# A change to a kernel

A Trainium2 kernel in raw Bass. Each change is traced through the code before it is run; then its result is given, and at the end why.

## The inputs

From the reference program:

~~~python
D_MODEL = 1024
BATCH = 1
SEQ = 1024
DEPTH = 1
GRID_W = 64
CTX_LEN = 256
HEAD_DIM = 64
ATTN_WIDTH = D_MODEL // 2
N_Q_HEADS = ATTN_WIDTH // HEAD_DIM
N_KV_HEADS = N_Q_HEADS // 4
Q_PER_KV = N_Q_HEADS // N_KV_HEADS
KV_WIDTH = N_KV_HEADS * HEAD_DIM
WINDOW = 128
BLOCK = 128
ROPE_BASE = 10000.0
RWKV_WIDTH = D_MODEL // 2
RWKV_HEAD_DIM = 64
RWKV_HEADS = RWKV_WIDTH // RWKV_HEAD_DIM
DECAY_LORA = 32
ICLR_LORA = 32
GATE_LORA = 96
RWKV_IN_WIDTH = 3 * RWKV_WIDTH + DECAY_LORA + ICLR_LORA + GATE_LORA
SHORT_CONV = 3
N_BRANCHES = 2
IN_WIDTH = ATTN_WIDTH + 2 * KV_WIDTH + RWKV_IN_WIDTH + N_BRANCHES * D_MODEL
D_FF = 4 * D_MODEL
N_MOD = 6
NORM_EPS = 1e-6
LNX_EPS = 1e-5 * RWKV_HEAD_DIM
IN_SPLITS = [ATTN_WIDTH, ATTN_WIDTH + KV_WIDTH, ATTN_WIDTH + 2 * KV_WIDTH,
             ATTN_WIDTH + 2 * KV_WIDTH + RWKV_IN_WIDTH]
DEPTH_2 = 2
SGU_HEADS = 4
SGU_HEAD_DIM = 64
SGU_W = SGU_HEADS * SGU_HEAD_DIM
CHUNK = 128
FNET_GROUPS = 4
FNET_GROUP_DIM = 64
V_DIM = 128
def setup_inputs(seed=0):
    out = dict(first_inputs(seed))
    for name, value in second_inputs(seed + 1).items():
        if name != "x":
            out[name + "_2"] = value
    return out
def setup_inputs(seed=0):
    import zlib
    import numpy as np
    out = dict(_drawn_inputs(seed))
    spreads = {}
    factors = {'ctx': 4.329,
     'norm1_g': 3.337,
     'sink': 64.0,
     'decay_w0': 3.139,
     'decay_w2': 3.361,
     'k_k': 8.0,
     'k_a': 2.74,
     'lnx_w': 8.0,
     'lnx_b': 8.0,
     'ctx_2': 7.539,
     'c_ctx_2': 3.0,
     'b_ada_2': 4.355,
     'sgu_norm_2': 8.0,
     'b_sgu_2': 8.0,
     'q_lora_norm_2': 8.0,
     'kv_lora_norm_2': 8.0,
     'q_norm_2': 8.0,
     'k_norm_2': 8.0}
    for name, (base, spread) in spreads.items():
        noise = np.random.default_rng([zlib.crc32(name.encode()), seed]).standard_normal(out[name].shape)
        drawn = base * np.exp(spread * noise) if base else spread * noise
        out[name] = jnp.asarray(drawn.astype(out[name].dtype))
    for name, factor in factors.items():
        out[name] = (out[name] * factor).astype(out[name].dtype)
    return out
~~~

## The kernel

This version passes the check below. Parts that the changes do not touch are left out, as marked.

~~~python
from contextlib import ExitStack
import numpy as np
import concourse.bass as bass
from concourse import mybir
F32 = mybir.dt.float32
I32 = mybir.dt.int32
U32 = mybir.dt.uint32
F32R = mybir.dt.float32r
ALU = mybir.AluOpType
ACT = mybir.ActivationFunctionType
AX = mybir.AxisListType
P = 128
D = 1024
KT = D // P
L = 1024
C = 256
T = L + C
CHUNKS = [(0, 512), (512, 512), (1024, 256)]
LAT = CHUNKS[:2]
HD = 64
NQ = 8
WQ, WKV, WRW = 512, 128, 1696
EPS = 1e-6
# ... lines 24 to 26 left out
    def __init__(self, nc, name):
        self.nc, self.name, self.sems, self.stack = nc, name, [], ExitStack()
# ... lines 29 to 31 left out
    def sb(self, name, shape, dt=F32, side="left"):
        return self.stack.enter_context(self.nc.sbuf_tensor(f"{self.name}_{name}", shape, dt, side=side))
    def ps(self, name, shape, dt=F32):
        return self.stack.enter_context(self.nc.psum_tensor(f"{self.name}_{name}", shape, dt))
    def sem(self, name):
        self.sems.append(self.nc.alloc_semaphore(name=f"{self.name}_{name}"))
        return self.sems[-1]
# ... lines 39 to 45 left out
class Chain:
    def __init__(self, eng, sem, i=None, per=0):
        self.eng, self.sem, self.i, self.per, self.n = eng, sem, i, per, 0
# ... lines 49 to 56 left out
class WeightsAhead:
    def __init__(self, nc, name, kt):
        self.nc, self.stack = nc, ExitStack()
        self.raw, self.hi, self.lo = (self.stack.enter_context(nc.sbuf_tensor(name + x, [P, kt, P], dt, side=RIGHT))[:]
                                      for x, dt in (("_w", F32), ("_hi", F32R), ("_lo", F32R)))
        self.sems = [nc.alloc_semaphore(name=name + x) for x in ("_full", "_hi_done", "_split_done")]
        self.full, self.hi_done, self.split_done = self.sems
        self.parts = 0
# ... lines 65 to 69 left out
    def split(self, pool):
# ... lines 71 to 77 left out
class SplitWeights:
    def __init__(self, nc, s, kt, ps_full, uses, ahead=None):
        self.nc, self.ps_full, self.uses = nc, ps_full, uses
        n = 2 if ahead is None else 1
        self.both = [s.sb(x, [P, n, kt, P], dt) for x, dt in (("w", F32), ("w_hi", F32R), ("w_lo", F32R))]
        self.raw, self.hi, self.lo = ([x[:, b] for b in range(n)] for x in self.both)
        self.passed = s.sem("w_passed")
        self.full, self.hi_done, self.split_done = (s.slots(x, n) for x in ("w_full", "w_hi", "w_split"))
        if ahead is not None:
            ahead.join(s)
            for x, y in ((self.raw, ahead.raw), (self.hi, ahead.hi), (self.lo, ahead.lo), (self.full, ahead.full),
                         (self.hi_done, ahead.hi_done), (self.split_done, ahead.split_done)):
                x.insert(0, y)
# ... lines 91 to 93 left out
    def split(self, pool, b, ordinal, full=None):
        nc = self.nc
        pool.wait_ge(self.full[b], ordinal * 16 + 16 if full is None else full)
        pool.wait_ge(self.ps_full[b], ordinal * self.uses)
# ... lines 98 to 109 left out
    def multiply(self, pe, b, ordinal, rhs, kt, spans, ps, rows=P, ready=None, norm=None):
        pe.wait_ge(self.split_done[b], ordinal + 1)
        for c, (t0, n) in enumerate(spans):
            for k in range(kt):
                if ready is not None:
                    pe.wait_ge(ready, c * kt + k + 1)
# ... lines 116 to 124 stand in the diff
            if ks[0]:
                pe.wait_ge(ready, value)
            for c, (t0, n) in enumerate(spans):
# ... lines 128 to 131 left out
        mm.then_inc(self.ps_full[b], 1)
class Modulation:
    W = 512
    BLOCK = 4 * W
    ALL = 6 * D // BLOCK
    def __init__(self, nc, s, ident, conds, w_ada, b_ada, mod, banks, ring=None, part=(0, ALL)):
        self.first, self.BLOCKS = part[0], part[1] - part[0]
        self.LOADS = self.BLOCKS * KT
        self.nc, self.ident, self.conds, self.w_ada, self.b_ada = nc, ident, conds, w_ada, b_ada
# ... lines 141 to 181 left out
    def multiply(self, pe, e):
        if e == 0:
            pe.wait_ge(self.silu_done, 1)
        b, k = e // KT, e % KT
        pe.wait_ge(self.w_full[e % self.ring], 16 * (e // self.ring + 1))
        for q in range(4):
            mm = self.nc.tensor.matmul(self.banks[b][32 * q:32 * q + 32, :], self.silu_sb[:, k],
                                       self.w[e % self.ring][:, q * self.W:(q + 1) * self.W], start=(k == 0),
                                       stop=(k == KT - 1), tile_position=(0, 32 * q))
        mm.then_inc(self.w_used[e % self.ring], 1)
# ... lines 192 to 207 left out
def first_norm(nc, name, ident, x, ctx, g_vec, conds, w_ada, b_ada, mod, h, room, y):
    TT = T // P
    tiles = [(k, t0, n) for t0, n in CHUNKS for k in range(KT)]
    NU = len(tiles)
    RING = 6
    with Stage(nc, name) as s:
# ... lines 214 to 218 left out
        g_rows, g, gain = s.sb("g_rows", [KT, P]), s.sb("g", [P, KT]), s.sb("gain", [P, 2, KT])
        sq, rs, diag = s.sb("sq", [P, D]), s.sb("rs", [P, TT]), s.sb("diag", [P, TT, P])
# ... lines 221 to 223 left out
        g_loaded, row_loaded = s.sem("g"), s.slots("row", TT)
        squared, mean_done, rooted, inv_done, diag_done = (s.sem("squared"), s.sem("mean"), s.sem("rooted"),
                                                           s.sem("inv"), s.sem("diag"))
        gained, turned, whole_done, hi_done = s.sem("gained"), s.sem("turned"), s.sem("whole"), s.sem("hi")
        lo_done = s.slots("lo")
        biased, g_turned, g_read = s.sem("biased"), s.sem("g_turned"), s.sem("g_read")
        own = [[u for u in range(NU) if (u % 3 == 0) == (e == 0)] for e in range(2)]
# ... lines 231 to 236 left out
        with nc.Block() as block:
# ... lines 238 to 292 left out
            def _(dve):
# ... lines 294 to 308 left out
                for n in range(2):
                    last = nc.vector.scalar_tensor_tensor(gain[:, n], col(mod, 1, n), 1.0, g[:], ALU.add, ALU.mult)
                last.then_inc(gained, 1)
                dve.wait_ge(gained, 1)
                for u, (k, t0, n) in enumerate(tiles):
                    j = 0 if t0 < L else 1
                    dve.wait_ge(turned, u + 1)
                    if u >= 4:
                        e = 0 if u - 4 in own[0] else 1
                        dve.wait_ge(lo_done[e], own[e].index(u - 4) + 1)
# ... lines 319 to 324 left out
                for b in range(1, m.BLOCKS):
                    m.read_out(dve, b)
# ... lines 327 to 345 stand in the diff
    def source(self, m, p):
        n, c0, w = self.spans[m]
        return self.groups[n][0][:, 2 * p:2 * p + 2, c0:c0 + w]
    def load(self, sp):
# ... lines 350 to 394 stand in the diff
        _, t0, _, dst, shift, _ = self.groups[n]
        t, q = slice(t0 + c0, t0 + c0 + w), m * self.PAIRS + p
        act.wait_ge(self.gain_done, len(self.groups))
        act.wait_ge(self.scaled, q + 1)
        for j in range(2):
            k, x = 2 * p + j, self.work[q % 2][:, j, 0:w]
            if self.split:
                self.nc.scalar.activation(dst[0][:, k, t], x, ACT.Identity, bias=shift[:, k:k + 1]
                                          ).then_inc(self.hi_done, 1)
# ... lines 404 to 429 stand in the diff
            self.nc.vector.memset(self.g[:], 1.0).then_inc(self.g_set, 1)
            dve.wait_ge(self.g_set, 1)
        for n, gr in enumerate(self.groups):
            if gr[5] is None:
                self.nc.vector.tensor_copy(self.gain[:, n], self.g[:]).then_inc(self.gain_done, 1)
# ... lines 435 to 444 stand in the diff
            n, c0, w = self.spans[m]
            t = slice(self.groups[n][1] + c0, self.groups[n][1] + c0 + w)
            hi, lo = self.groups[n][3]
            shift = self.groups[n][4]
            for j in range(2):
                k, u = 2 * p + j, 2 * q + j
                dve.wait_ge(self.hi_done, u + 1)
# ... lines 452 to 489 stand in the diff
        self.rows = rooms
        assert len(self.rows) == 8
        self.tiles = [(k, t0, n) for t0, n in CHUNKS for k in range(KT)]
        self.loaded, self.turned, self.x_done = s.slots("row", T // P), s.sem("row_turned"), s.sem("x")
# ... lines 494 to 498 left out
    def turn(self, pe):
        for u, (k, t0, n) in enumerate(self.tiles):
            if u >= 4:
                pe.wait_ge(self.x_done, u - 3)
            for i in range(n // P):
# ... lines 504 to 506 left out
                tr = self.nc.tensor.transpose(self.banks[u % 4][:, i * P:(i + 1) * P],
# ... lines 508 to 514 stand in the diff
            g = 0 if t0 < L else 1
            x, c0 = self.norm.groups[g][0], t0 - g * L
            own = x[:, k, c0:c0 + n]
            dve.wait_ge(self.turned, u + 1)
            self.nc.vector.scalar_tensor_tensor(own, self.banks[u % 4][:, 0:n], self.gates[g][:, k:k + 1], own,
                                                ALU.mult, ALU.add).then_inc(self.x_done, 1)
# ... lines 521 to 528 stand in the diff
            @block.sync
            def _(sp):
# ... lines 531 to 535 left out
                side.load_small(pool)
                side.load(pool)
# ... lines 538 to 551 stand in the diff
            def _(act):
                side.silu(act)
                norm.activate(act)
# ... lines 555 to 564 left out
def add_store(nc, name, ident, xT, acc, gate, out):
    TT = L // P
    with Stage(nc, name) as s:
        rows, res = s.sb("rows", [P, TT, D]), s.sb("res", [P, 4, D])
        gate_row = s.sb("gate_row", [P, D])
        pg, ps = s.ps("pg", [P, D]), s.ps("ps", [P, 3, D])
        row_loaded, gated, gate_ready, turned = (s.slots("row", TT), s.slots("gated"), s.sem("gate_ready"),
                                                 s.sem("turned"))
        spread, done, stored = s.sem("spread"), s.sem("done"), s.slots("stored", 4)
# ... lines 574 to 627 left out
def project_qkv(nc, name, cst, ident, h, w_in, qT, kT, v, spare, ahead):
    NT = 6
# ... lines 630 to 634 left out
        ps = s.ps("ps", [P, 3, 512])
# ... lines 636 to 719 left out
        ps = s.ps("ps", [P, 2, 2, 512])
        ps_full, ps_free, stored = s.slots("ps_full"), s.slots("ps_free"), s.slots("stored")
# ... lines 722 to 764 left out
        ps = s.ps("ps", [P, 2, 3, 512])
        cw_loaded, zeroed, tail_conv = s.sem("cw"), s.sem("zeroed"), s.sem("tail")
        ps_full, ps_free, conv_done = s.slots("ps_full"), s.slots("ps_free"), s.slots("conv")
# ... lines 768 to 868 left out
        rest, total = (s.sb(x, [P, 4, 2]) for x in ("rest", "total"))
# ... lines 870 to 872 left out
        loaded, ready, s_full, max_done, sums = (s.sem("loaded"), s.sem("ready"), s.sem("s_full"), s.sem("max"),
                                                 s.slots("sums"))
        t_done, rested, copied_a, copied_v, pv_done = (s.slots("t_done"), s.sem("rested"), s.sem("copied_a"),
                                                       s.sem("copied_v"), s.sem("pv"))
        side_done = s.sem("side")
# ... lines 878 to 1043 left out
    first = [m * TT + t0 // P for m, t0, _ in units]
# ... lines 1045 to 1047 left out
        sq, rs = s.sb("sq", [P, 3, 512]), s.sb("rs", [P, 4 * TT, 2])
        hg, gout = s.sb("hg", [96, L]), s.sb("gout", [P, 2, L])
        ss, bc, pg = s.ps("ss", [P, 4 * TT, 2]), s.ps("bc", [P, 3, 512]), s.ps("pg", [P, 2, 2, 512])
        loaded, scaled, squared, summed, picked = (s.sem("loaded"), s.sem("scaled"), s.sem("squared"),
                                                   s.sem("summed"), s.sem("picked"))
        clamped, rooted, inv_done, spread, keys_done = (s.sem("clamped"), s.sem("rooted"), s.sem("inv"),
                                                        s.sem("spread"), s.sem("keys"))
# ... lines 1055 to 1138 left out
    def __init__(self, names, late=(), since=0):
        self.late = names
        self.names, self.since = [x for x in names if x not in late], since
# ... lines 1142 to 1152 left out
    PE = Order([("gb",), ("gk",), ("tb",), ("tv",), ("m0",)] + [(x, lv) for lv in range(1, LEVELS) for x in "tx"] +
               [(x, c) for c in cs for x in ("rhs", "u", "y", "s")], [("y", c) for c in cs], CT)
# ... lines 1155 to 1161 left out
    AHEAD = (2, 3)
# ... lines 1163 to 1477 left out
        S = s.sb("S", [P, 2, 4, RCH])
# ... lines 1479 to 1533 left out
        sq, bon, a = s.sb("sq", [P, 2, 512]), s.sb("bon", [P, 2, 512]), s.sb("a", [P, 2, 512])
        th, yn = s.sb("th", [P, 2, 2, 512]), s.sb("yn", [P, 2, 512])
        pick, rs = s.sb("pick", [P, 2]), s.sb("rs", [P, 4 * NU, 2])
        pm, pb, pa = s.ps("pm", [P, 512]), s.ps("pb", [P, 512]), s.ps("pa", [P, 2, 512])
        ss = s.ps("ss", [P, 4 * NU, 2])
        vec_loaded, loaded, zeroed, g_loaded, vec_done = (s.sem("vec_loaded"), s.sem("loaded"), s.sem("zeroed"),
                                                          s.slots("g_loaded", 4), s.sem("vec"))
        vec_turned, vec_read = s.sem("vec_turned"), s.sem("vec_read")
        a_done, mean_done, bon_sum, picked = s.sem("a"), s.sem("mean"), s.sem("bon_sum"), s.sem("picked")
        tanh_done, added, affine, squared, summed = (s.sem("tanh"), s.sem("added"), s.sem("affine"), s.sem("squared"),
                                                     s.sem("summed"))
        centred, bon_done, bonus, eps_done, rooted, inv_done = (s.sem("centred"), s.sem("bon"), s.sem("bonus"),
                                                                s.sem("eps"), s.sem("rooted"), s.sem("inv"))
        spread, mixed, done = s.sem("spread"), s.sem("mixed"), s.sem("done")
# ... lines 1548 to 1550 left out
        side = beside(s, [px[:, b] for b in range(3)])
        bc = [pm[:], pb[:], pa[:, 0], pa[:, 1]]
# ... lines 1553 to 1594 left out
                def sums(q):
                    pe.wait_ge(bon_done, q + 1)
                    if q:
                        pe.wait_ge(bonus, q)
                    nc.tensor.matmul(pb[:], ones64[:], bon[:, q % 2], start=True, stop=True).then_inc(bon_sum, 1)
                    pe.wait_ge(squared, q + 1)
                    for c in range(4):
                        mm = nc.tensor.matmul(ss[:, 4 * q + c], sq[:, q % 2, c * P:(c + 1) * P], pick[:], start=True,
                                              stop=True)
                    mm.then_inc(summed, 1)
# ... lines 1605 to 1713 left out
        ps = s.ps("ps", [P, 2, len(spans), 512])
        ps_full, ps_free = s.slots("ps_full"), s.slots("ps_free")
        hi_done, lo_done = s.sem("hi_done"), s.sem("lo_done")
# ... lines 1717 to 1757 left out
def columns_of(w, kt=None):
    return lambda m: by_tiles(w)[:, :, bass.ds(m * P, P)]
def flat(ap):
    return ap.rearrange("p a t -> p (a t)")
# ... lines 1762 to 1770 left out
    def __init__(self, nc, name, dram, mats):
        self.stack, self.dram, self.mats = ExitStack(), dram, mats
        self.room = self.stack.enter_context(nc.sbuf_tensor(name, [P, 4, L], F32, side=RIGHT))
        self.w = self.stack.enter_context(nc.sbuf_tensor(name + "_w", [P, 2, 4, P], F32, side=RIGHT))
        self.loaded = nc.alloc_semaphore(name=name + "_loaded")
# ... lines 1776 to 1779 left out
def merge_branches(nc, name, ident, ya, yr, mats, gates_dram, out, x, xT, ahead, source):
# ... lines 1781 to 1783 left out
    with Stage(nc, name) as s:
# ... lines 1785 to 1788 left out
        ps = s.ps("ps", [P, 2, 4, 512])
# ... lines 1790 to 1792 left out
        ps_full, weighed, added, x_read = s.sem("ps_full"), s.sem("weighed"), s.sem("added"), s.sem("x_read")
# ... lines 1794 to 1801 left out
        with nc.Block() as block:
# ... lines 1803 to 1873 left out
            def _(dve):
                for m in range(KT):
                    banks = ps[:, at["out", m] % 2]
                    dve.wait_ge(ps_full, at["out", m] + 1)
# ... lines 1878 to 1883 left out
def mlp(nc, name, ones, ident, groups, g_vec, w_up, w_down, xT, gate):
# ... lines 1885 to 1887 left out
    assert w_up.shape[1] == Q * D
    with Stage(nc, name) as s:
# ... lines 1890 to 1901 stand in the diff
                for step in (step_up, step_down):
# ... lines 1903 to 1909 left out
        with nc.Block() as block:
# ... lines 1911 to 1919 left out
            def _(pool):
                tiles(pool, lambda b, q, i: w.split(pool, b, up_no(q, i)),
                      lambda b, q, i: w.split(pool, b, down_no(q, i)))
# ... lines 1923 to 1928 stand in the diff
                def down(b, q, i):
                    pe.wait_ge(ps_free[b], down_no(q, i))
                    w.multiply(pe, b, down_no(q, i), hid, KT, LAT, ps[:, b])
# ... lines 1932 to 1979 left out
SGU_W, FNET_W, Q_LORA, KV_LORA, ROPE_W = 256, 256, 256, 128, 64
NOPE, VD, MH = 128, 128, 4
QK = NOPE + ROPE_W
MIX_F, MIX_Q = 512, 768
def project_mixers(nc, name, ones, ident, groups, sums_of, w_in, tokens, uT, vn, fT, pq, kvr, norm_parts, norm_rs):
    spans = [x for x in CHUNKS if x[0] < tokens]
# ... lines 1986 to 1990 left out
    with Stage(nc, name) as s:
        h = tuple(s.sb(x, [P, KT, T], F32R, RIGHT) for x in ("h_hi", "h_lo"))
        sq = s.sb("sq", [P, 2, SGU_W])
        ss = s.sb("ss", [P, rows])
        groups = [(*gr[:3], h, *gr[4:]) for gr in groups]
        bank = s.ps("bank", [P, 8, 512])
        ps, pv = bank[:, 0:6].rearrange("p (a c) t -> p a c t", a=2), bank[:, 6:8]
        FIRST = [[bank[:, c] for c in (0, 1, 2)], [bank[:, c] for c in (7, 3, 4)]]
        more = s.sb("more", [P, 2, 2, 512])
# ... lines 2000 to 2007 stand in the diff
                                                       [flat(more[:, b]) for b in range(2)])
        mul_done, read = s.slots("mul"), s.sem("read")
        w = SplitWeights(nc, s, KT, mul_done, 1)
        v_done, v_read, sums, eps_done, rooted, inv_done = (s.sem("v_done"), s.sem("v_read"), s.sem("sums"),
                                                            s.sem("eps"), s.sem("rooted"), s.sem("inv"))
        with nc.Block() as block:
# ... lines 2014 to 2033 left out
            def _(pe):
                if adds is not None:
                    adds.turn(pe)
# ... lines 2037 to 2042 stand in the diff
                    if c:
                        pe.wait_ge(norm.scaled, c * norm.PAIRS)
                    for k in range(KT):
                        pe.wait_ge(norm.lo_done, c * KT + k + 1)
                        for b in range(2):
                            for j, (x, y) in enumerate(((w.hi, h[0]), (w.hi, h[1]), (w.lo, h[0]))):
                                mm = nc.tensor.matmul(FIRST[b][c][:, 0:n], x[b][:, k], y[:, k, t0:t0 + n],
# ... lines 2050 to 2057 stand in the diff
                        pe.wait_ge(read, m - 1)
                        w.multiply(pe, m % 2, m // 2, h, KT, spn, ps[:, m % 2])
# ... lines 2060 to 2065 left out
                for t in range(rows):
                    if t == 1:
                        pe.wait_ge(latents.mean_done, len(norm_parts))
# ... lines 2069 to 2073 left out
                                                  x[:, k, t * P:(t + 1) * P], y[:, :, k],
                                                  start=(k + j == 0), stop=(k == KT - 1 and j == 2))
# ... lines 2076 to 2085 stand in the diff
                    if m == 1:
                        nc.scalar.activation(dst[:, 0:512], FIRST[1][0], func)
                        last = nc.scalar.activation(dst[:, 512:n], bank[:, 3:5].rearrange("p c t -> p (c t)")[:, 0:n - 512],
# ... lines 2089 to 2098 left out
                for t in range(rows):
                    if t >= 2:
                        act.wait_ge(sums, t - 1)
# ... lines 2102 to 2104 left out
                    nc.scalar.activation(sq[:, t % 2], vn[:, t], ACT.Square, accum_out=ss[:, t:t + 1]
                                         ).then_inc(sums, 1)
# ... lines 2107 to 2125 left out
class LatentNorms:
    def __init__(self, nc, s, ones, ident, parts, rs, sq, ss):
        self.nc, self.ones, self.ident, self.parts, self.rs, self.sq, self.ss = nc, ones, ident, parts, rs, sq, ss
        self.units = [(i, t0, n) for i, (_, _, _, _, spans) in enumerate(parts) for t0, n in spans]
        self.first = [sum(n for _, _, n in self.units[:u]) // P for u in range(len(self.units))]
        TT = sum(n for _, _, n in self.units) // P
        assert TT == rs.shape[1]
        self.of = [[u for u, x in enumerate(self.units) if x[0] == i] for i in range(len(parts))]
        self.ends = [self.first[us[0]] for us in self.of] + [TT]
        self.squared, self.summed, self.mean_done, self.rooted, self.inv_done = (
            s.sem("lat_squared"), s.sem("lat_summed"), s.sem("lat_mean"), s.sem("lat_rooted"), s.sem("lat_inv"))
# ... lines 2137 to 2144 left out
    def sums(self, pe, i):
        for u in self.of[i]:
            n, tiles = self.units[u][2], self.parts[i][1]
            pe.wait_ge(self.squared, u + 1)
            for c in range(n // P):
                at = self.first[u] + c
                for k in range(tiles):
                    mm = self.nc.tensor.matmul(self.ss[:, at:at + 1], self.sq[u][:, k, c * P:(c + 1) * P],
                                               self.ones[:, 0:1], start=(k == 0), stop=(k == tiles - 1))
            mm.then_inc(self.summed, 1)
    def means(self, dve):
        dve.wait_ge(self.summed, len(self.units))
        for i, (_, _, width, _, _) in enumerate(self.parts):
# ... lines 2158 to 2167 left out
        self.bc, self.g = bc, s.sb("norm_g", [P, len(self.parts), 2])
        self.loaded, self.spread, self.done = s.sem("norm_loaded"), s.sem("norm_spread"), s.sem("norm_done")
# ... lines 2170 to 2174 left out
        for u, (_, _, n) in enumerate(self.units):
# ... lines 2176 to 2193 left out
    def __init__(self, nc, s, ident, uT, vn, sgu_norm, w_sgu, b_sgu, tokens, mixT, pT, pz):
        self.nc, self.ident, self.uT, self.vn, self.mixT, self.pT, self.pz = nc, ident, uT, vn, mixT, pT, pz
        self.sources, self.rows = (sgu_norm, w_sgu, b_sgu), tokens // P
        self.wr, self.wT = s.sb("gate_wr", [P, 4, P]), s.sb("gate_wT", [P, 4, P])
        self.norm, self.bias = s.sb("gate_norm", [P, 2]), s.sb("gate_bias", [P, 2, P])
        self.z = s.sb("gate_z", [P, 2, 2, P])
        self.loaded, self.turned, self.copied, self.mixed, self.z_done, self.done = (
            s.sem("gate_loaded"), s.sem("gate_turned"), s.sem("gate_copied"), s.sem("gate_mixed"), s.sem("gate_z"),
            s.sem("gate_done"))
# ... lines 2203 to 2483 left out
                def sums(u):
                    j, _, n, _ = units[u]
                    w, r = n // 4, base[u]
                    pe.wait_ge(squared, u + 1)
                    for i, (x, row, p) in enumerate(((sq[:, u % 2, 0], r, 0), (sq[:, u % 2, 1], r + 1, 0),
                                                     (sqr[:, u % 2], r, 2 - j))):
                        for c in QUARTERS:
                            mm = nc.tensor.matmul(ss[j][32 * c:32 * c + 32, 0:w], pick[:, p, 32 - row:64 - row],
                                                  x[:, c * w:(c + 1) * w], start=(r + i == 0),
                                                  stop=(part_ends(u) and i == 2), tile_position=(0, 32 * c))
                    mm.then_inc(summed, 1)
# ... lines 2495 to 2778 left out
    def sb(stack, name, shape, dt=F32):
        return stack.enter_context(nc.sbuf_tensor(name, shape, dt))
# ... lines 2781 to 2812 left out
    def sb(stack, name, shape, dt=F32):
        return stack.enter_context(nc.sbuf_tensor(name, shape, dt))
# ... lines 2815 to 2828 left out
E_N, FE = 16, 512
FT = FE // P
def choose_tokens(nc, name, ones, ident, norm_groups, w_router, groups, idx, gain, quarter_idx, h_dram, acc_dram,
# ... lines 2832 to 2836 left out
    SPANS = [(0, 512), (512, 512)] + [(L, C)] * with_ctx
    NS = len(SPANS)
    R = 32 * NS
    A, B, X = slice(0, 32), slice(32, 64), slice(64, 96)
    with Stage(nc, name) as s:
# ... lines 2842 to 2847 left out
        first, ahead = s.sb("first", [P, E_N]), s.sb("ahead", [P, E_N])
        out, zero = s.sb("out", [P, 2, D]), s.sb("zero", [P, D])
# ... lines 2850 to 2856 stand in the diff
        aff_copied = s.sem("aff_copied")
        def side_loads(t):
            return [] if side is None else range(t * side.LOADS // rows, (t + 1) * side.LOADS // rows)
        w_zeroed, w_loaded, pads_set, logits, lg_copied, lg_turned = (
            s.sem("w_zeroed"), s.sem("w"), s.sem("pads_set"), s.sem("logits"), s.sem("lg_copied"), s.sem("lg_turned"))
# ... lines 2862 to 2865 left out
        with nc.Block() as block:
# ... lines 2867 to 2885 left out
                    side.load_small(pool)
                    side.load(pool)
# ... lines 2888 to 2902 stand in the diff
                for c in range(4):
                    tr = nc.tensor.transpose(pT[:, c * P:c * P + R], lg[:, c * P:(c + 1) * P], ident[0:R, 0:R])
# ... lines 2905 to 2951 left out
            def _(dve):
# ... lines 2953 to 2986 left out
                for part, (t0, _) in zip((A, B, X), SPANS):
                    to = lists[part, :, ::-1] if part == B else lists[part]
# ... lines 2989 to 3019 left out
    def __init__(self, nc, name, w_gate, w_up):
        self.stack, self.mats = ExitStack(), (w_gate, w_up)
        self.room = self.stack.enter_context(nc.sbuf_tensor(name + "_room", [P, self.PIECES, 2, 1024], F32, side=RIGHT))
        self.full = [nc.alloc_semaphore(name=f"{name}_full{c}") for c in range(self.PIECES)]
# ... lines 3024 to 3335 left out
    def sb(stack, name, shape, dt=F32, side="left"):
        return stack.enter_context(nc.sbuf_tensor(nm + name, shape, dt, side=side))
# ... lines 3338 to 3397 left out
        def sb(name, shape):
            return stack.enter_context(nc.sbuf_tensor(name, shape, F32))
# ... lines 3400 to 3484 left out
~~~

## The check

Each version is built for the chip and then run in the instruction-level simulator with its race detector on. The run must end, and the outputs must be finite and agree with the reference within bounds. A version can fail by a data race, a semaphore race, a deadlock, NaN or inf, wrong values, a read of memory that it has not written, or a refusal by the build. The simulator fills memory that was never written with NaN and refuses most reads of bytes that still belong to an earlier tile. The race detector takes semaphore waits and drains, with what follows from them, as order. Queue order serves between TensorE's matmuls and transposes, except in the row-tile case below; on another engine it does not order a compute instruction's write after an earlier compute instruction's read, whatever the distance. It also counts as data races, when nothing orders them, two engines on one PSUM bank and 32-partition quadrant, reads included; two matmuls from different row tiles of one tiling mode into one bank and quadrant; and two Pool instructions in which different Q7 cores both read or both write the same 16 partitions, the cores being counted from each operand's start partition. A wait on an engine's compute instruction covers its earlier compute instructions. Most reads of SBUF or PSUM bytes last written under another tensor's name are refused, padding included.

## Change 1, to the kernel above

~~~diff
--- before.py
+++ after.py
@@ -116,9 +116,12 @@
                 for j, (w, x) in enumerate(((self.hi, rhs[0]), (self.hi, rhs[1]), (self.lo, rhs[0]))):
                     mm = self.nc.tensor.matmul(ps[0:rows, c, 0:n], w[b][:, k, 0:rows], x[:, k, t0:t0 + n],
                                                start=(k + j == 0), stop=(k == kt - 1 and j == 2))
+                    if norm is not None and (c, k, j) == (len(spans) - 1, kt - 1, 2):
+                        mm.then_inc(self.ps_full[b], 1)
                 if norm is not None:
-                    norm.sums_between(pe, c, k)
-        mm.then_inc(self.ps_full[b], 1)
+                    norm.between(pe, c, k)
+        if norm is None:
+            mm.then_inc(self.ps_full[b], 1)
     def multiply_parted(self, pe, b, ordinal, rhs, kt, spans, ps, ready, value):
         pe.wait_ge(self.split_done[b], ordinal + 1)
         for ks in (range(kt - 1), (kt - 1,)):
@@ -327,19 +330,24 @@
                     m.put_out(dve, b)
 class Norm:
     PAIRS = KT // 2
-    def __init__(self, nc, s, ones, ident, groups, g_vec, bc, work=None):
+    AHEAD = PAIRS + 2
+    def __init__(self, nc, s, ones, ident, groups, g_vec, ss, bc, work=None, rs=None):
         self.nc, self.ones, self.ident, self.groups, self.g_vec, self.bc = nc, ones, ident, groups, g_vec, bc
         self.spans = [(n, c0, min(512, gr[2] - c0)) for n, gr in enumerate(groups) for c0 in range(0, gr[2], 512)]
+        self.NP = len(self.spans) * self.PAIRS
         self.split, self.plain = isinstance(groups[0][3], tuple), groups[0][4] is None
         self.g, self.gain = s.sb("norm_g", [P, KT]), s.sb("norm_gain", [P, len(groups), KT])
-        self.eps = s.sb("norm_eps", [P, 1])
         if work is None:
             room = s.sb("norm_work", [P, 4, 2, 512])
             work = [room[:, b] for b in range(4)]
+        if rs is None:
+            rs = s.sb("norm_rs", [P, P * len(self.spans)])
         self.sq, self.work = work[0:2], work[2:4]
-        self.g_loaded, self.squared, self.summed, self.rooted, self.inv_done = (
-            s.sem("norm_g"), s.sem("norm_squared"), s.sem("norm_summed"), s.sem("norm_rooted"), s.sem("norm_inv"))
-        self.eps_set, self.gain_done = s.sem("norm_eps"), s.sem("norm_gain")
+        self.ss, self.rs = ([x[:, P * m:P * m + w // 4] for m, (_, _, w) in enumerate(self.spans)] for x in (ss, rs))
+        self.g_loaded, self.squared, self.summed, self.mean_done = (s.sem("norm_g"), s.sem("norm_squared"),
+                                                                    s.sem("norm_summed"), s.sem("norm_mean"))
+        self.rooted, self.inv_done, self.spread, self.gain_done = (s.sem("norm_rooted"), s.sem("norm_inv"),
+                                                                   s.sem("norm_spread"), s.sem("norm_gain"))
         self.scaled, self.out_done, self.hi_done, self.lo_done = (s.sem("norm_scaled"), s.sem("norm_out"),
                                                                   s.sem("norm_hi"), s.sem("norm_lo"))
         self.g_set = s.sem("norm_g_set")
@@ -350,45 +358,29 @@
         if self.g_vec is not None:
             with self.nc.allow_non_contiguous_dma("a vector into columns"):
                 sp.dma_start(self.g[:], self.g_vec.rearrange("(k p) -> p k", p=P)).then_inc(self.g_loaded, 16)
-    def square(self, act, m, p, ready=None):
-        w, r = self.spans[m][2], m * self.PAIRS + p
+    def square(self, act, r, ready=None):
+        m, p = r // self.PAIRS, r % self.PAIRS
         if ready is not None:
-            act.wait_ge(ready, m * KT + 2 * p + 2)
+            act.wait_ge(ready, 2 * r + 2)
         if r >= 2:
             act.wait_ge(self.summed, r - 1)
-        self.nc.scalar.activation(self.sq[r % 2][:, :, 0:w], self.source(m, p), ACT.Square).then_inc(self.squared, 1)
+        self.nc.scalar.activation(self.sq[r % 2][:, :, 0:self.spans[m][2]], self.source(m, p), ACT.Square
+                                  ).then_inc(self.squared, 1)
     def root(self, act, m):
-        own = self.bc[:, m, 0:self.spans[m][2]]
-        act.wait_ge(self.eps_set, 1)
-        act.wait_ge(self.summed, (m + 1) * self.PAIRS)
-        self.nc.scalar.activation(own, own, ACT.Sqrt, bias=self.eps[:, 0:1], scale=1.0 / D).then_inc(self.rooted, 1)
-    def activate(self, act):
-        NS, PAIRS = len(self.spans), self.PAIRS
-        for p in range(PAIRS):
-            self.square(act, 0, p)
-        if NS > 1:
-            self.square(act, 1, 0)
+        act.wait_ge(self.mean_done, m + 1)
+        self.nc.scalar.activation(self.rs[m], self.rs[m], ACT.Sqrt).then_inc(self.rooted, 1)
+    def activate(self, act, ready=None):
+        first = self.NP if ready is not None else min(self.AHEAD, self.NP)
+        for r in range(first):
+            self.square(act, r, ready)
         self.root(act, 0)
-        for m in range(NS):
-            for p in range(PAIRS):
-                if m + 1 < NS and p + 1 < PAIRS:
-                    self.square(act, m + 1, p + 1)
-                if m + 2 < NS and p + 1 == PAIRS:
-                    self.square(act, m + 2, 0)
-                if m + 1 < NS and p + 1 == PAIRS:
-                    self.root(act, m + 1)
-                if not self.plain:
-                    self.modulate(act, m, p)
-    def activate_behind(self, act, ready):
-        NS, PAIRS = len(self.spans), self.PAIRS
-        for m in range(NS):
-            for p in range(PAIRS):
-                self.square(act, m, p, ready)
-            if m:
-                self.root(act, m - 1)
-        self.root(act, NS - 1)
-        for m in range(NS):
-            for p in range(PAIRS):
+        for q in range(self.NP):
+            m, p = q // self.PAIRS, q % self.PAIRS
+            if first <= q + self.AHEAD < self.NP:
+                self.square(act, q + self.AHEAD)
+            if p == self.PAIRS - 1 and q + 1 < self.NP:
+                self.root(act, m + 1)
+            if not self.plain:
                 self.modulate(act, m, p)
     def modulate(self, act, m, p):
         n, c0, w = self.spans[m]
@@ -404,26 +396,37 @@
             else:
                 self.nc.scalar.activation(dst[:, k, t], x, ACT.Identity, scale=self.gain[:, n, k:k + 1],
                                           bias=shift[:, k:k + 1]).then_inc(self.out_done, 1)
-    def sum_pair(self, pe, m, p):
-        w, r = self.spans[m][2], m * self.PAIRS + p
+    def sum_pair(self, pe, r):
+        m, p = r // self.PAIRS, r % self.PAIRS
+        w = self.spans[m][2] // 4
         pe.wait_ge(self.squared, r + 1)
         for j in range(2):
-            mm = self.nc.tensor.matmul(self.bc[:, m, 0:w], self.ones[:], self.sq[r % 2][:, j, 0:w],
-                                       start=(p + j == 0), stop=(p == self.PAIRS - 1 and j == 1))
+            for c in range(4):
+                mm = self.nc.tensor.matmul(self.ss[m][32 * c:32 * c + 32], self.ones[:, 0:32],
+                                           self.sq[r % 2][:, j, c * w:(c + 1) * w], start=(p + j == 0),
+                                           stop=(p == self.PAIRS - 1 and j == 1), tile_position=(0, 32 * c))
         mm.then_inc(self.summed, 1)
     def sums(self, pe, m):
         for p in range(self.PAIRS):
-            self.sum_pair(pe, m, p)
+            self.sum_pair(pe, m * self.PAIRS + p)
     def first_sums(self, pe):
-        self.sums(pe, 0)
-        if len(self.spans) > 1:
-            self.sum_pair(pe, 1, 0)
-    def sums_between(self, pe, m, k):
-        to = m * self.PAIRS + (k + 1) // 2 + self.PAIRS
-        if k % 2 and to < len(self.spans) * self.PAIRS:
-            self.sum_pair(pe, to // self.PAIRS, to % self.PAIRS)
+        for r in range(min(self.AHEAD, self.NP)):
+            self.sum_pair(pe, r)
+    def spread_one(self, pe, m):
+        w = self.spans[m][2] // 4
+        pe.wait_ge(self.inv_done, m + 1)
+        for c in range(4):
+            mm = self.nc.tensor.matmul(self.bc[:, m, c * w:(c + 1) * w],
+                                       self.ident[:, 32 * c:32 * c + 1].to_broadcast([P, P]), self.rs[m],
+                                       start=True, stop=True)
+        mm.then_inc(self.spread, 1)
+    def between(self, pe, m, k, sums=True):
+        r = m * self.PAIRS + k // 2 + self.AHEAD
+        if sums and k % 2 and r < self.NP:
+            self.sum_pair(pe, r)
+        if k == 5 and m + 1 < len(self.spans):
+            self.spread_one(pe, m + 1)
     def gains(self, dve):
-        self.nc.vector.memset(self.eps[:], EPS).then_inc(self.eps_set, 1)
         if self.g_vec is not None:
             dve.wait_ge(self.g_loaded, 16)
         else:
@@ -435,10 +438,12 @@
             else:
                 self.nc.vector.scalar_tensor_tensor(self.gain[:, n], gr[5], 1.0, self.g[:], ALU.add, ALU.mult
                                                     ).then_inc(self.gain_done, 1)
+    def mean(self, dve, m):
+        dve.wait_ge(self.summed, (m + 1) * self.PAIRS)
+        self.nc.vector.tensor_scalar(self.rs[m], self.ss[m], 1.0 / D, EPS, ALU.mult, ALU.add).then_inc(self.mean_done, 1)
     def inverse(self, dve, m):
-        own = self.bc[:, m, 0:self.spans[m][2]]
         dve.wait_ge(self.rooted, m + 1)
-        self.nc.vector.reciprocal(own, own).then_inc(self.inv_done, 1)
+        self.nc.vector.reciprocal(self.rs[m], self.rs[m]).then_inc(self.inv_done, 1)
     def scale(self, dve):
         def rest(q):
             m, p = q // self.PAIRS, q % self.PAIRS
@@ -452,38 +457,43 @@
                 self.nc.vector.scalar_tensor_tensor(lo[:, k, t], self.work[q % 2][:, j, 0:w], shift[:, k:k + 1],
                                                     hi[:, k, t].bitcast(F32), ALU.add, ALU.subtract
                                                     ).then_inc(self.lo_done, 1)
-        for m, (n, c0, w) in enumerate(self.spans):
-            self.inverse(dve, m)
-            dve.wait_ge(self.inv_done, m + 1)
-            for p in range(self.PAIRS):
-                q = m * self.PAIRS + p
-                if self.plain:
-                    dve.wait_ge(self.gain_done, len(self.groups))
-                    for k in range(2 * p, 2 * p + 2):
-                        self.nc.vector.scalar_tensor_tensor(
-                            self.groups[n][3][:, k, self.groups[n][1] + c0:self.groups[n][1] + c0 + w],
-                            self.groups[n][0][:, k, c0:c0 + w], self.gain[:, n, k:k + 1], self.bc[:, m, 0:w],
-                            ALU.mult, ALU.mult).then_inc(self.out_done, 1)
-                    continue
-                if self.split:
-                    dve.wait_ge(self.gain_done, len(self.groups))
-                    if q >= 2:
-                        dve.wait_ge(self.lo_done, 2 * (q - 2) + 2)
-                    for j in range(2):
-                        last = self.nc.vector.scalar_tensor_tensor(
-                            self.work[q % 2][:, j, 0:w], self.groups[n][0][:, 2 * p + j, c0:c0 + w],
-                            self.gain[:, n, 2 * p + j:2 * p + j + 1], self.bc[:, m, 0:w], ALU.mult, ALU.mult)
-                    last.then_inc(self.scaled, 1)
-                    if q:
-                        rest(q - 1)
-                    continue
+        self.mean(dve, 0)
+        self.inverse(dve, 0)
+        dve.wait_ge(self.gain_done, len(self.groups))
+        for q in range(self.NP):
+            m, p = q // self.PAIRS, q % self.PAIRS
+            n, c0, w = self.spans[m]
+            last = p == self.PAIRS - 1
+            if p == 0:
+                dve.wait_ge(self.spread, m + 1)
+            if self.plain:
+                for k in range(2 * p, 2 * p + 2):
+                    self.nc.vector.scalar_tensor_tensor(
+                        self.groups[n][3][:, k, self.groups[n][1] + c0:self.groups[n][1] + c0 + w],
+                        self.groups[n][0][:, k, c0:c0 + w], self.gain[:, n, k:k + 1], self.bc[:, m, 0:w],
+                        ALU.mult, ALU.mult).then_inc(self.out_done, 1)
+            elif self.split:
+                if q >= 2:
+                    dve.wait_ge(self.lo_done, 2 * (q - 2) + 2)
+                for j in range(2):
+                    ins = self.nc.vector.scalar_tensor_tensor(
+                        self.work[q % 2][:, j, 0:w], self.groups[n][0][:, 2 * p + j, c0:c0 + w],
+                        self.gain[:, n, 2 * p + j:2 * p + j + 1], self.bc[:, m, 0:w], ALU.mult, ALU.mult)
+                ins.then_inc(self.scaled, 1)
+            else:
                 if q >= 2:
                     dve.wait_ge(self.out_done, 2 * (q - 2) + 2)
                 self.nc.vector.tensor_tensor(self.work[q % 2][:, :, 0:w], self.source(m, p),
                                              self.bc[:, m, 0:w].unsqueeze(1).to_broadcast([P, 2, w]), ALU.mult
                                              ).then_inc(self.scaled, 1)
-        if self.split:
-            rest(len(self.spans) * self.PAIRS - 1)
+            if last and q + 1 < self.NP:
+                self.mean(dve, m + 1)
+            if self.split and p:
+                rest(q - 1)
+            if last and q + 1 < self.NP:
+                self.inverse(dve, m + 1)
+            if self.split and last:
+                rest(q)
 class ExpertSums:
     def __init__(self, nc, s, ident, acc, gates, norm, banks, rooms):
         self.nc, self.ident, self.acc, self.gates, self.norm, self.banks = nc, ident, acc, gates, norm, banks
@@ -508,7 +518,7 @@
                                               self.rows[t % 8][:, k * P:(k + 1) * P], self.ident)
             tr.then_inc(self.turned, 1)
             if k % 2 and t0:
-                self.norm.sum_pair(pe, u // KT - 1, k // 2)
+                self.norm.sum_pair(pe, (u - KT) // 2)
         self.norm.sums(pe, len(CHUNKS) - 1)
     def add(self, dve):
         for u, (k, t0, n) in enumerate(self.tiles):
@@ -521,8 +531,8 @@
 def final_norm(nc, name, ones, ident, xT, g_vec, ctx, cT, beside):
     with Stage(nc, name) as s:
         rows = s.sb("rows", [P, C // P, D])
-        bc, pc = s.ps("bc", [P, 2, 512]), s.ps("pc", [P, C // P, KT, P])
-        norm = Norm(nc, s, ones, ident, [(xT, 0, L, xT, None, None)], g_vec, bc)
+        ss, bc, pc = s.ps("ss", [P, 512]), s.ps("bc", [P, 2, 512]), s.ps("pc", [P, C // P, KT, P])
+        norm = Norm(nc, s, ones, ident, [(xT, 0, L, xT, None, None)], g_vec, ss, bc)
         side = beside(s, [s.ps("side", [P, 512])[:]])
         row_loaded, turned = s.slots("row"), s.sem("turned")
         with nc.Block() as block:
@@ -538,14 +548,19 @@
             @block.tensor
             def _(pe):
                 side.turn_conds(pe)
-                norm.sums(pe, 0)
+                norm.first_sums(pe)
+                norm.spread_one(pe, 0)
+                for r in range(norm.AHEAD, norm.NP):
+                    norm.sum_pair(pe, r)
                 for t in range(C // P):
                     pe.wait_ge(row_loaded[t], 16)
                     for k in range(KT):
                         tr = nc.tensor.transpose(pc[:, t, k], rows[:, t, k * P:(k + 1) * P], ident)
                     tr.then_inc(turned, 1)
-                norm.sums(pe, 1)
-                for e in range(side.LOADS):
+                for e in range(3):
+                    side.multiply(pe, e)
+                norm.spread_one(pe, 1)
+                for e in range(3, side.LOADS):
                     side.multiply(pe, e)
                 side.turn(pe, 0)
             @block.scalar
@@ -1890,12 +1905,12 @@
         hid = s.sb("hid_hi", [P, KT, L], F32R), s.sb("hid_lo", [P, KT, L], F32R)
         pos, sq = s.sb("pos", [P, 2, L]), s.sb("sq", [P, L])
         ps = s.ps("ps", [P, 2, 2, 512])
-        bc = s.ps("bc", [P, 2, 512])
+        ss, bc = s.ps("ss", [P, 512]), s.ps("bc", [P, 2, 512])
         ps_full, ps_free, hi_done = s.slots("ps_full"), s.slots("ps_free"), s.slots("hi")
         hid_done, squared = s.slots("hid"), s.slots("squared")
         w = SplitWeights(nc, s, KT, ps_full, 1)
         own = s.sb("norm_room", [P, 2, 512])
-        norm = Norm(nc, s, ones, ident, groups, g_vec, bc,
+        norm = Norm(nc, s, ones, ident, groups, g_vec, ss, bc,
                     [x.rearrange("p (a t) -> p a t", a=2) for x in (pos[:, 0], pos[:, 1], sq[:], flat(own[:]))])
         def tiles(eng, step_up, step_down):
             with eng.Fori(0, Q) as q:
@@ -1923,6 +1938,7 @@
             @block.tensor
             def _(pe):
                 norm.first_sums(pe)
+                norm.spread_one(pe, 0)
                 def up(b, q, i):
                     pe.wait_ge(ps_free[b], up_no(q, i))
                     w.multiply(pe, b, up_no(q, i), h, KT, LAT, ps[:, b])
@@ -2000,8 +2016,9 @@
         latents = LatentNorms(nc, s, ones, ident, norm_parts, norm_rs,
                               [more[:, 0], more[:, 1], sq[:]][:len(spans)] + [more[:, 0, 0:1], more[:, 0, 1:2], more[:, 1, 0:1]],
                               bank[:, 7])
-        norm = Norm(nc, s, ones, ident, groups, None, bank[:, 3:6],
-                    [flat(x)[:, c:c + 1024].rearrange("p (a t) -> p a t", a=2) for x in (fT[:], pq) for c in (0, 1024)])
+        norm = Norm(nc, s, ones, ident, groups, None, bank[:, 6], bank[:, 3:6],
+                    [flat(x)[:, c:c + 1024].rearrange("p (a t) -> p a t", a=2) for x in (fT[:], pq) for c in (0, 1024)],
+                    flat(sq[:]))
         adds = None if sums_of is None else ExpertSums(nc, s, ident, *sums_of, norm,
                                                        [bank[:, b] for b in (0, 1, 2, 7)],
                                                        [flat(x)[:, c:c + D] for x in (uT[:], vn[:], kvr) for c in (0, D)] +
@@ -2037,6 +2054,7 @@
                     pe.wait_ge(adds.x_done, len(adds.tiles))
                 else:
                     norm.first_sums(pe)
+                norm.spread_one(pe, 0)
                 for b in range(2):
                     pe.wait_ge(w.split_done[b], 1)
                 for c, (t0, n) in enumerate(spans):
@@ -2050,8 +2068,7 @@
                                                       start=(k + j == 0), stop=(k == KT - 1 and j == 2))
                             if (c, k) == (len(spans) - 1, KT - 1):
                                 mm.then_inc(mul_done[b], 1)
-                        if adds is None:
-                            norm.sums_between(pe, c, k)
+                        norm.between(pe, c, k, sums=adds is None)
                 pe.wait_ge(norm.lo_done, len(CHUNKS) * KT)
                 for m, (_, spn, _, _) in enumerate(TILES):
                     if m >= 2:
@@ -2076,10 +2093,7 @@
                     mm.then_inc(v_done, 1)
             @block.scalar
             def _(act):
-                if adds is not None:
-                    norm.activate_behind(act, adds.x_done)
-                else:
-                    norm.activate(act)
+                norm.activate(act, None if adds is None else adds.x_done)
                 for m, (_, spn, dst, func) in enumerate(TILES):
                     act.wait_ge(mul_done[m % 2], m // 2 + 1)
                     n = spn[-1][0] + spn[-1][1]
@@ -2850,7 +2864,8 @@
         pl = s.ps("pl", [P, 512])
         pT = s.ps("pT", [P, 3 * 512])
         ps = s.ps("ps", [P, 2, KT, P])
-        norm = Norm(nc, s, ones, ident, norm_groups, None, pT[:].rearrange("p (b t) -> p b t", b=3))
+        norm = Norm(nc, s, ones, ident, norm_groups, None, ps[:, 0, 0:4].rearrange("p k t -> p (k t)"),
+                    pT[:].rearrange("p (b t) -> p b t", b=3))
         row_turned, row_copied, row_stored = s.sem("row_turned"), s.sem("row_copied"), s.slots("row_stored")
         zero_set, zero_stored = s.sem("zero_set"), s.sem("zero_stored")
         side = None if beside is None else beside(s, [pT[:, b * 512:(b + 1) * 512] for b in range(3)])
@@ -2888,15 +2903,15 @@
             @block.tensor
             def _(pe):
                 norm.first_sums(pe)
+                norm.spread_one(pe, 0)
                 pe.wait_ge(w_loaded, 16)
                 for j, (t0, n) in enumerate(SPANS):
                     for k in range(KT):
                         pe.wait_ge(norm.out_done, j * KT + k + 1)
                         mm = nc.tensor.matmul(pl[32 * j:32 * j + 32, 0:n], w[:, k], hT[:, k, t0:t0 + n],
                                               start=(k == 0), stop=(k == KT - 1), tile_position=(0, 32 * j))
-                        if k == KT - 1 and j == NS - 1:
-                            mm.then_inc(logits, 1)
-                        norm.sums_between(pe, j, k)
+                        norm.between(pe, j, k)
+                mm.then_inc(logits, 1)
                 pe.wait_ge(pads_set, PADS)
                 pe.wait_ge(lg_copied, 1)
                 pe.wait_ge(norm.scaled, NS * norm.PAIRS)
~~~

### Trace

1. The diff in order.
- `multiply`: with a norm, the `ps_full` increment moves onto the last matmul; `sums_between` becomes `between`.
- `Norm.__init__`: AHEAD = 6, NP, new operand `ss`, optional `rs`, eps gone, new semaphores mean_done and spread. `ss[m]` is columns 128m onward, w/4 wide.
- `square`, `root`, `activate`: one flat index r; the root moves to `rs[m]` in SBUF; `activate_behind` is folded in.
- `sum_pair`: four column-tile matmuls into `ss[m]`, one per quadrant.
- `first_sums`, `spread_one`, `between`: six pairs ahead; the inverse is spread into `bc[:, m]`.
- `gains`, `mean`, `inverse`, `scale`: the eps memset goes; DVE reads `ss[m]` and writes `rs[m]`.
- ExpertSums: flat pair index.
- final_norm: new PSUM `ss`, new PE order. mlp: new `ss`.
- project_mixers: `ss` is bank 6, `rs` is `sq`, a spread is added.
- choose_tokens: `ss` is the first bank of `ps`; the logits increment moves.

2. `multiply` first. The test `(c, k, j) == (len(spans) - 1, kt - 1, 2)` is met once, so `ps_full[b]` still gains one per call, and with no norm the old increment remains. The count holds.

3. Is the arithmetic right? For w = 512, `sum_pair` takes tokens c*128 to c*128+127 and puts their sums on all 32 rows of quadrant c, columns 128m to 128m+127. `spread_one` uses identity column 32c broadcast over 128 columns, so every output row is `rs[32c, t]`, written at `bc[:, m, c*128...]`. For w = 256, w/4 is 64 and the same mapping holds. `mean` computes sum/D + EPS, followed by a plain Sqrt and a reciprocal. The values match the old formula. Quadrant c is written in full by 32 stationary columns, so no row of `rs` is unset.

4. Accumulation bits: `start` on pair 4 clears the whole bank in its quadrant. Pairs are issued in r order, so span 0's group has closed at r = 3. Column tiles occupy separate quadrants. The clear removes bits, not data, so `ss[0]` keeps its sums.

5. Operands and space. final_norm has ss 1 bank, bc 2, pc 2*8*128*4 = 8192 bytes or 4, side 1: 8 in all. mlp has ps 4, ss 1, bc 2: 7. choose_tokens keeps pl 1, pT 3, ps 4. Bank 6 in project_mixers is apart from `bc` (3 to 5) and FIRST (0, 1, 2, 7, 3, 4). `norm_rs` costs at most 1536 bytes; `sq` in the mixers is 512 columns, enough for 3*128. DVE's `tensor_scalar` has one PSUM input and an SBUF output, and `reciprocal` now works in SBUF. All are legal.

6. Deadlock, split case with two spans. ACT squares 0 to 5; square(5) waits summed >= 4. PE sums 0 to 5. DVE's mean(0) needs summed >= 4, then root(0), inverse(0), spread_one(0). In the PE loop at c = 0, k = 1 gives r = 0+0+6 = 6 and k = 3 gives r = 7. At k = 5, `spread_one(1)` needs inv_done >= 2. DVE at q = 3 runs mean(1), needing summed >= 8, which k = 3 supplied; then rest(2), then inverse(1), which needs ACT's root(1), issued at q = 3 before modulate(3). PE's own wait at k = 5 is for lo_done 6, which rest(2) gives. No cycle. With three spans, r = 8 is summed at k = 5 before the spread; square(8) is at ACT's q = 2 and needs summed >= 7. This also closes. The last trips have r >= NP and issue nothing.

7. final_norm order: PE sums 0 to 5, spreads 0, sums 6 and 7, then runs transposes and three multiplies, then spreads 1. ACT issues square(6) at q = 0 and square(7) at q = 1, with `plain` skipping modulate. mean(1) gets summed 8 from pair 7. No wait is stranded.

8. Now the shared bank. Previously the sums of span m went to `self.bc[:, m, 0:w]`, a bank per span. Now `x[:, P * m:P * m + w // 4]` puts every span into one 2 KiB bank, and all four quadrants are written for every span. Can DVE read span 0's columns while TensorE writes span 1's? The read is `mean(dve, 0)`: `dve.wait_ge(self.summed, (m + 1) * self.PAIRS)`, so summed >= 4, then `tensor_scalar(self.rs[m], self.ss[m], ...)`. The write is `sum_pair(pe, 4)`, whose only wait is `pe.wait_ge(self.squared, r + 1)`, so squared >= 5.

9. Does squared >= 5 imply that mean(0) has finished? The fifth square on ACT is square(4), in `for r in range(first): self.square(act, r, ready)` with first = 6, ahead of `self.root(act, 0)`. Its wait is summed >= 3. ACT's first wait on mean_done is in root(0), after square(5). PE's first wait on inv_done is in `spread_one(pe, 0)`, after pairs 4 and 5. So neither wait chain leading to pair 4 passes through mean_done. In the other direction, mean(0) waits for pair 3 only, not for pair 4 or 5. The read of `ss[0]` and eight matmuls in each of pairs 4 and 5 are unordered.

10. Do the different columns excuse it? The Trainium skill's PSUM page says that a TensorE write and a VectorE access to one bank and quadrant at once collide, even at disjoint columns, and raise an error; the stated check counts that too. DVE reads all 128 partitions, so every quadrant is shared. The finding stands: in mlp and final_norm, `ss` is [P, 512] F32, exactly one bank; project_mixers and choose_tokens likewise use one.

11. Is it confined to the first span? Mean(1) waits summed >= 8, while pair 8 in a three-span norm waits squared >= 9; ACT issues square(8) at q = 2 after root(0) and the modulates of earlier pairs, none of which follows mean(1). The same gap recurs. With `adds`, all twelve squares come first, so it is wider.

12. Remaining accesses: spread_one(1) writes `bc` bank 1 while DVE reads bank 0, which is disjoint. FIRST[1][1] on bank 3 waits `norm.scaled` >= 4, which covers the reads of bc[0]. `rs[m]` passes from mean to root to inverse to spread under mean_done, rooted and inv_done. In choose_tokens the last `between` issues nothing, and `mm.then_inc(logits, 1)` marks the last logits matmul.

13. Weighing: values, counts and space hold. The missing order between `mean(0)` and `sum_pair(4)` is present on every schedule, in each norm with more than one span, and comes before any output. The forecast is a data race: a PSUM bank conflict between VectorE's read of `ss[0]` and TensorE's writes of `ss[1]`.

Verdict before the run: it fails with a data race (chance of passing: 4 in 100).

### Result

The version failed with a data race.

~~~text
PsumBankConflict: PSUM bank conflict (core 0): DVE READ(mlp_ss) and the earlier PE WRITE(mlp_ss) both use PSUM bank 4, partitions 0-31, and nothing orders them: the earlier instruction is PE instruction #13045 and engine DVE is only synchronized with PE instructions through #13040.
Prior Instruction I-18255 :  PE Matmult out=[dt.float32@mlp_ss_set+128:[[512, 32], [1, 128]]] in=[dt.float32@mlp_pos_set+512:[[2048, 128], [1, 128]], dt.float32@ones_set:[[128, 128], [1, 32]]] start_tensor_calc=False stop_tensor_calc=False tile_size=(128, 32) tile_position=(0, 0) 
Current Instruction I-19178 : DVE TensorScalarPtr wait:S[mlp_norm_summed]>=4 out=[dt.float32@mlp_norm_rs_set:[[256, 128], [1, 128]]] in=[dt.float32@mlp_ss_set:[[512, 128], [1, 128]], 0.0009765625, 0.000001] op0=AluOpType.mult reverse0=False op1=AluOpType.add reverse1=False apply_transpose=False is_tensor_scalar_addr=False is_scalar_tensor_tensor=False is_tensor_tensor_scan=False negate_second_output=False  update:S[mlp_norm_mean]++1
~~~

## Trying a fix

Steps 8 to 11 found it: PE #13045, writing `mlp_ss`+128 from `mlp_pos`+512, is pair 4 (j = 1, c = 0); DVE's `mean(dve, 0)` is ordered only through #13040, pair 3's end. Each span needs mean-before-next-pair order; ExpertSums needs mean-after-all, because `add` precedes `scale`.

~~~diff
--- before.py
+++ after.py
@@ -336,4 +336,5 @@
         self.spans = [(n, c0, min(512, gr[2] - c0)) for n, gr in enumerate(groups) for c0 in range(0, gr[2], 512)]
         self.NP = len(self.spans) * self.PAIRS
+        self.behind = False
         self.split, self.plain = isinstance(groups[0][3], tuple), groups[0][4] is None
         self.g, self.gain = s.sb("norm_g", [P, KT]), s.sb("norm_gain", [P, len(groups), KT])
@@ -400,4 +401,6 @@
         m, p = r // self.PAIRS, r % self.PAIRS
         w = self.spans[m][2] // 4
+        if m and p == 0 and not self.behind:
+            pe.wait_ge(self.mean_done, m)
         pe.wait_ge(self.squared, r + 1)
         for j in range(2):
@@ -440,5 +443,5 @@
                                                     ).then_inc(self.gain_done, 1)
     def mean(self, dve, m):
-        dve.wait_ge(self.summed, (m + 1) * self.PAIRS)
+        dve.wait_ge(self.summed, self.NP if self.behind else (m + 1) * self.PAIRS)
         self.nc.vector.tensor_scalar(self.rs[m], self.ss[m], 1.0 / D, EPS, ALU.mult, ALU.add).then_inc(self.mean_done, 1)
     def inverse(self, dve, m):
@@ -498,4 +501,5 @@
     def __init__(self, nc, s, ident, acc, gates, norm, banks, rooms):
         self.nc, self.ident, self.acc, self.gates, self.norm, self.banks = nc, ident, acc, gates, norm, banks
+        norm.behind = True
         self.rows = rooms
         assert len(self.rows) == 8
~~~

Pair 4 now follows `mean(dve, 0)` and pair 8 follows `mean(dve, 1)`. Neither mean needs the pair it holds back: pair 8 comes at k = 5, after k = 3 supplied summed >= 8, and `mean` precedes `rest(2)`. With ExpertSums no pair waits for a mean, and every mean waits for all twelve pairs, so `turn` cannot stall. Space is unchanged. The main risk is a second fault in the new spread or a reused room. Chance of passing: 82 in 100.

The patched version passed the check.

The pass confirms that the two waits order each read of the shared bank against the next span's matmuls, and that they close without a deadlock; the patched version was not run on a chip. It cures the fault. It gives up the overlap of `mean(dve, 0)` with pairs 4 and 5, that of `mean(dve, 1)` with pair 8 in a three-span choose_tokens, and with ExpertSums that of `mean(dve, 0)` with the last pairs. The calls of `add` and `scale` stand in left-out lines, but the printed waits ask for `add` first: `mean(dve, 0)` needs pair 0, and its square waits for `x_done`, which `add` raises. No run tested the `behind` branch alone.

## Why change 1 failed

The deciding rule is that two engines on one PSUM bank and quadrant need an order even at disjoint columns; the check and the Trainium skill's PSUM page state it. Before the change, `self.bc[:, m, 0:w]` gave each span its own bank, so running ahead into the next span was harmless. On a chip (not run), the PSUM page says an actual overlap raises `PSUM_COLLISION` and mostly spoils the reads.

The trace in hindsight. Steps 8 to 10 decided it, and they hold for mlp, which the message shows. Step 11 is false in part. Its further overlap, pair 8 against `mean(1)`, holds by the code for a three-span norm in choose_tokens, where PE waits on `out_done` from ACT. It is false for the split norm in project_mixers without `adds`: there pair 8 follows PE's wait for `lo_done` >= 6, and DVE issues `rest(2)`, which gives that count, after `mean(1)`. With `adds`, "wider" holds in the number of pairs, but they are other pairs: `add` comes before `scale`, and its last wait, for `turned` >= 24, already covers pairs 4 to 6, so the pairs left unordered against `mean(0)` are 7 to 11. Step 13 is therefore false for that case where it says that the missing order between `mean(0)` and `sum_pair(4)` is present in each norm with more than one span. The run shows none of these cases. Steps 6 and 7 found no cycle, and the patched version ends with further waits added. Its pass also supports the arithmetic of step 3 and the clearing rule of step 4, which it leaves unchanged.

To carry over. When per-span PSUM sums move into one shared bank while the producer runs ahead into the next span, check that each other engine's access, read or write, is ordered against the next span's matmuls by bank and quadrant, since disjoint columns do not help.
